# A change to a kernel

A Trainium2 kernel in raw Bass for eight cores. Each change is traced through the code before it is run; then its result is given, and at the end why.

## The inputs

From the reference program:

~~~python
D_MODEL = 1024
BATCH = 8
SEQ = 4096
DEPTH = 2
EPS = 1e-6
N_BRANCH = 4
BRANCH_WIDTH = D_MODEL // 2
GRID_W = 64
FNET_GROUPS = 4
FNET_GROUP_DIM = BRANCH_WIDTH // FNET_GROUPS
NAT_HEADS = 8
NAT_HEAD_DIM = BRANCH_WIDTH // NAT_HEADS
WIN_ROWS = 8
WIN_COLS = 16
CONV_WIDTH = 31
CONV_PAD = CONV_WIDTH // 2
CHUNK = 128
SGU_GROUPS = 4
SGU_GROUP_DIM = BRANCH_WIDTH // SGU_GROUPS
W_ = BRANCH_WIDTH
IN_SPLITS = (W_, 4 * W_, 6 * W_, 8 * W_, 12 * W_)
IN_COLS = 12 * W_ + N_BRANCH * D_MODEL
def setup_inputs(seed: int = 0) -> dict:
    key = jax.random.key(seed)
    ks = jax.random.split(key, 16)
    f32 = jnp.float32
    L, D, W = DEPTH, D_MODEL, BRANCH_WIDTH
    return {
        "x": jax.random.normal(ks[0], (BATCH, SEQ, D), f32),
        "norm_g": 1.0 + 0.02 * jax.random.normal(ks[1], (L, D), f32),
        "w_in": jax.random.normal(ks[2], (L, D, IN_COLS), f32) * D ** -0.5,
        "nat_rpb": 0.02 * jax.random.normal(ks[3], (L, NAT_HEADS, 2 * WIN_ROWS - 1, 2 * WIN_COLS - 1), f32),
        "conv_w": jax.random.normal(ks[4], (L, CONV_WIDTH, W), f32) * CONV_WIDTH ** -0.5,
        "conv_b": 0.01 * jax.random.normal(ks[5], (L, W), f32),
        "conv_ln_g": 1.0 + 0.02 * jax.random.normal(ks[6], (L, W), f32),
        "conv_ln_b": 0.01 * jax.random.normal(ks[7], (L, W), f32),
        "sgu_ln_g": 1.0 + 0.02 * jax.random.normal(ks[8], (L, W), f32),
        "sgu_ln_b": 0.01 * jax.random.normal(ks[9], (L, W), f32),
        "sgu_w": jax.random.normal(ks[10], (L, SGU_GROUPS, CHUNK, CHUNK), f32) * CHUNK ** -0.5,
        "sgu_b": 1.0 + 0.02 * jax.random.normal(ks[11], (L, SGU_GROUPS, CHUNK), f32),
        "w_branch": jax.random.normal(ks[12], (L, N_BRANCH, W, D), f32) * W ** -0.5,
        "w_out": jax.random.normal(ks[13], (L, D, D), f32) * D ** -0.5,
        "final_g": 1.0 + 0.02 * jax.random.normal(ks[14], (D,), f32),
    }
~~~

## The kernel

This version passes the check below. Parts that the changes do not touch are left out, as marked.

~~~python
import contextlib
import numpy as np
import ml_dtypes
import concourse.bass as bass
import concourse.mybir as mybir
from concourse.bass_utils import run_bass_kernel_spmd
F32 = mybir.dt.float32
BF16 = mybir.dt.bfloat16
AF = mybir.ActivationFunctionType
ALU = mybir.AluOpType
NPBF = ml_dtypes.bfloat16
T = 4096
D = 1024
W = 512
L = 2
EPS = 1e-6
def host_consts():
    c = {}
    c["ident"] = np.eye(128, dtype=np.float32).astype(NPBF)
# ... lines 20 to 22 left out
    c["cs128"] = np.concatenate([np.cos(ang) * s128, np.sin(ang) * s128], axis=1).astype(NPBF)
    t1 = np.arange(64)
    phi = 2 * np.pi * np.outer(t1, t1) / 64.0
    C, S = np.cos(phi) / 8.0, np.sin(phi) / 8.0
    f1 = np.zeros((128, 128), np.float64)
    f1[0:64, 0:64] = C
    f1[64:128, 0:64] = -S
    f1[0:64, 64:128] = S
    f1[64:128, 64:128] = C
    c["f1"] = f1.astype(NPBF)
# ... lines 33 to 36 left out
    dft = np.concatenate([np.cos(th) / 8.0, -np.sin(th) / 8.0], axis=0)
    c["dft"] = dft.reshape(128, 4096).astype(NPBF)
    c["ones512"] = np.full((128, 128), 1.0 / 512.0, np.float32).astype(NPBF)
    stk = np.zeros((128, 32), np.float32)
    stk[np.arange(128), np.arange(128) % 32] = 1
    c["stack32"] = stk
    c["neghalf"] = np.full((128, 4), -0.5, np.float32)
    return c
def conv_taps(w):
    w = np.concatenate([w, np.zeros((L, 1, W), np.float32)], axis=1)
# ... lines 47 to 54 left out
        for at, r0, k_row0, nrow in ((0, 24, 20, 16), (512, 0, 0, 12), (896, 56, 52, 12)):
# ... lines 56 to 71 left out
    def tick(self, name, key, by=1):
        self.n[name] = self.n.get(name, 0) + by
        self.count[name, key] = self.n[name]
        return by
# ... lines 76 to 79 left out
    def at(self, name, key):
        return 1 if self.first is None else self.first.count[name, key]
# ... lines 82 to 87 left out
def write(book):
# ... lines 89 to 91 left out
    x_in = din("x", [T, D])
    ng_in = din("norm_g_bc", [L, 128, D])
    fg_in = din("final_g_bc", [128, D])
    win_in = din("w_in", [L, D, 10240])
    wbr_in = din("w_branch", [L, 4 * W, D])
    wout_in = din("w_out", [L, D, D])
# ... lines 98 to 103 left out
    c_ident = din("c_ident", [128, 128], BF16)
    c_cs128 = din("c_cs128", [128, 256], BF16)
    c_f1 = din("c_f1", [128, 128], BF16)
    c_dft = din("c_dft", [128, 4096], BF16)
    c_ones512 = din("c_ones512", [128, 128], BF16)
    c_neghalf = din("c_neghalf", [128, 4])
    c_stack32 = din("c_stack32", [128, 32])
    out_t = nc.dram_tensor("out", [T, D], F32, kind="ExternalOutput")
# ... lines 112 to 120 left out
    thm_d = scratch("thm", [4 * D, T])
    ys_d = scratch("ys", [4 * W, T])
    x1_d = scratch("x1", [T, D], F32)
    stack = contextlib.ExitStack()
    NBF = 103 * 1024
    SB = stack.enter_context(nc.sbuf_tensor("sb", [128, NBF], BF16))
    SBF = SB.bitcast(F32)
    PSH = [stack.enter_context(nc.psum_tensor("ps%d" % i, [128, 512], F32)) for i in range(8)]
    PS = [p[:] for p in PSH]
    PSB = [p.bitcast(BF16)[:] for p in PSH]
    class Arena:
        def __init__(self, base=0):
            self.off = base
        def bf(self, n):
            o = self.off
            self.off += (n + 31) // 32 * 32
            assert self.off <= NBF, self.off
            return SB[:, o:o + n]
        def f32(self, n):
            o = self.off
            self.off += (2 * n + 31) // 32 * 32
            assert self.off <= NBF, self.off
            return SBF[:, o // 2:o // 2 + n]
    A0 = Arena()
    ident = A0.bf(128)
    cs128 = A0.bf(256)
    f1 = A0.bf(128)
    ones512 = A0.bf(128)
    neghalf = A0.f32(4)
    eps_t = A0.f32(1)
    dft = A0.bf(4096)
    dftv = dft.rearrange("p (a b) -> p a b", b=64)
    BASE = A0.off
    TOP0 = NBF - (16 * D + 8 * D + 32 * 512)
    TOPW = NBF - 16 * D
    _AT = Arena(TOP0)
    thm0 = _AT.bf(32 * 512).rearrange("p (j t) -> p j t", j=32)
    wo = _AT.bf(8 * D).rearrange("p (j d) -> p j d", j=8)
    wbr = _AT.bf(16 * D).rearrange("p (j d) -> p j d", j=16)
    zeros = wbr[:, 0, 0:64]
    A1 = Arena(BASE)
    hT = A1.bf(8 * T).rearrange("p (k t) -> p k t", k=8)
    AT0 = A1.off
    aT = A1.bf(4 * T).rearrange("p (g t) -> p g t", g=4)
    wbuf = [A1.bf(8 * 512).rearrange("p (k c) -> p k c", k=8) for _ in range(2)]
    SH = A1.off
    g_bc = A1.f32(D)
    xt = [A1.f32(D) for _ in range(8)]
    sqj = [A1.bf(D) for _ in range(4)]
    hb = [A1.bf(D) for _ in range(8)]
    ms = [A1.f32(4) for _ in range(2)]
    rstd = [A1.f32(4) for _ in range(2)]
    A3 = Arena(SH)
    stage = [A3.bf(T) for _ in range(2)]
    thb_ = [A3.bf(512) for _ in range(2)]
    vst = [A3.bf(512) for _ in range(4)]
    vsts_ = [A3.f32(6) for _ in range(4)]
    vmv = [A3.f32(2) for _ in range(4)]
    vve = [A3.f32(1) for _ in range(4)]
    rs3s = [A3.f32(1) for _ in range(4)]
    SH3 = A3.off
    A2 = Arena(A3.off)
    Qs = A2.bf(64 * 128)
    Ass = [A2.bf(128 * 64) for _ in range(2)]
    XW = 540
    A5 = Arena(NBF - 22112)
    X4s = [A5.bf(16 * XW).rearrange("p (g t) -> p g t", g=16) for _ in range(2)]
    taps = A5.bf(128 * 32).rearrange("p (j c) -> p j c", c=32)
    cws = A5.f32(128)
    stack32 = A5.f32(32)
    cv = [A5.f32(3) for _ in range(4)]
    hg = [A5.f32(1) for _ in range(4)]
    hbv = [A5.f32(1) for _ in range(4)]
# ... lines 194 to 236 left out
    def by_tile(out, src):
        return (out.rearrange("p (c r w) -> p r c w", c=4, r=8), src.rearrange("p (r c w) -> p r c w", c=4, r=8))
# ... lines 239 to 247 left out
    xt7 = [A7.f32(D) for _ in range(4)]
    sq7s = [A7.f32(D) for _ in range(2)]
    ms7s = [A7.f32(1) for _ in range(2)]
    rs7s = [A7.f32(1) for _ in range(2)]
    fg_bc = A7.f32(D)
# ... lines 253 to 259 left out
    S = Sems()
    tick, frees, at = book.tick, book.frees, book.at
    PHASES = 5
    xsrc = [x_in, x1_d]
# ... lines 264 to 300 left out
    def stage1_blocks(grp):
        return ([grp - 1] if grp >= 1 else []) + ([7] if grp == 7 else [])
    def evac_by(kind, idx, g, blk):
        return "dve" if blk % 2 == 0 else "act"
    with nc.Block() as block:
        @block.tensor
        def _(e):
            holder = [None] * 8
            turn = [0]
            side = [0]
            def bank(key, b=None, of=8):
                if b is None:
                    b = turn[0] % of
                    turn[0] = (b + 1) % of
                if holder[b] is not None:
                    name, v = book.freed(holder[b])
                    if name:
                        e.wait_ge(S[name], v)
                holder[b] = key
                book.put_bank(key, b)
                return b
            def side_bank(key):
                side[0] = (side[0] + 1) % 4
                return bank(key, 4 + side[0])
            def phase_end(p):
                e.drain().then_inc(S["phase_over"], 1)
                e.wait_ge(S["phase_over"], 5 * (p + 1))
            def zrows(l, idx, i):
                b = bank(("z", l, idx, 0, i), of=4)
                for k in range(8):
                    ins = e.matmul(PS[b], lhsT=hT[:, k, i * 128:(i + 1) * 128], rhs=wbuf[POS[idx] % 2][:, k, :],
                                   start=(k == 0), stop=(k == 7))
                ins.then_inc(S["projected"], tick("projected", (l, idx, 0, i)))
            def zgroup(l, idx, g, blk, of=4):
                b = bank(("z", l, idx, g, blk), of=of)
                wv, c0 = wbuf[POS[idx] % 2], g * 128
                if idx in (4, 5):
                    wv, c0 = wbuf[POS[4 + g // 2] % 2], (idx - 4) * 256 + g % 2 * 128
                for k in range(8):
# ... lines 340 to 346 stand in the diff
                e.wait_ge(S["weights_loaded0"], at("weights_loaded0", (l, 0)))
                for grp in range(8):
                    for i in range(grp * 4, grp * 4 + 4):
                        b = bank(("tr", l, i), 4 + i % 4)
                        e.wait_ge(S["h_scaled"], at("h_scaled", (l, i)))
                        for c in range(8):
                            ins = e.transpose(out=PSB[b][:, c * 128:(c + 1) * 128],
                                              in_=hb[i % 8][:, c * 128:(c + 1) * 128], identity=ident)
                        ins.then_inc(S["h_turned"], tick("h_turned", (l, i)))
                    for blk in stage1_blocks(grp):
                        e.wait_ge(S["hT_by_act"], at("hT_by_act", (l, 4 * blk + 2)))
                        e.wait_ge(S["hT_by_dve"], at("hT_by_dve", (l, 4 * blk + 3)))
                        for g in range(4):
                            zgroup(l, 0, g, blk, 4)
                phase_end(P0)
                def inputs():
                    for g in range(4):
                        if g % 2 == 0:
                            wn = "weights_loaded%d" % (POS[4 + g // 2] % 2)
                            e.wait_ge(S[wn], at(wn, (l, 4 + g // 2)))
                        for blk in range(8):
                            for idx in (4, 5):
                                zgroup(l, idx, g, blk)
                                yield
                    e.wait_ge(S["weights_loaded%d" % (POS[6] % 2)], at("weights_loaded%d" % (POS[6] % 2), (l, 6)))
                    for n in range(32):
                        zgroup(l, 6, n // 8, n % 8)
                        yield
                    e.wait_ge(S["weights_loaded%d" % (POS[7] % 2)], at("weights_loaded%d" % (POS[7] % 2), (l, 7)))
                    for i in range(32):
                        zrows(l, 7, i)
                        yield
                def fourier():
                    for g in range(4):
                        Qv = Qs.rearrange("p (t m) -> p t m", m=128)
                        Av = Ass[g % 2].rearrange("p (m k) -> p m k", k=64)
                        for tb in range(16):
                            b = side_bank(("f", l, g, tb))
                            for j in range(4):
                                lh = aT[:, g, tb * 4 + j:T:64]
                                e.matmul(PS[b][0:64, j * 128:(j + 1) * 128], lhsT=lh, rhs=cs128[:, 0:128], start=True, stop=True)
                                ins = e.matmul(PS[b][64:128, j * 128:(j + 1) * 128], lhsT=lh, rhs=cs128[:, 128:256],
                                               start=True, stop=True)
                            ins.then_inc(S["fourier_step"], tick("fourier_step", (l, g, tb)))
                            yield
                        e.wait_ge(S["fourier_by_dve"], at("fourier_by_dve", (l, g, 14)))
                        e.wait_ge(S["fourier_by_act"], at("fourier_by_act", (l, g, 15)))
                        for mb in range(16):
                            b = side_bank(("f", l, g, 16 + mb))
                            for j in range(8):
                                lh = Qv[:, :, mb * 8 + j]
                                e.matmul(PS[b][0:64, j * 64:(j + 1) * 64], lhsT=lh, rhs=f1[:, 0:64], start=True, stop=True)
                                ins = e.matmul(PS[b][64:128, j * 64:(j + 1) * 64], lhsT=lh, rhs=f1[:, 64:128], start=True, stop=True)
                            ins.then_inc(S["fourier_step"], tick("fourier_step", (l, g, 16 + mb)))
                            yield
                        e.wait_ge(S["fourier_by_dve"], at("fourier_by_dve", (l, g, 30)))
                        e.wait_ge(S["fourier_by_act"], at("fourier_by_act", (l, g, 31)))
                        for kb in range(8):
                            b = side_bank(("f", l, g, 32 + kb))
                            for j in range(8):
                                k1 = kb * 8 + j
                                ins = e.matmul(PS[b][:, j * 64:(j + 1) * 64], lhsT=Av[:, :, k1], rhs=dftv[:, k1, :],
                                               start=True, stop=True)
# ... lines 410 to 415 stand in the diff
                for kind, idx in CHUNKS:
                    wn = "weights_loaded%d" % (POS[idx] % 2)
                    e.wait_ge(S[wn], at(wn, (l, idx)))
                    for g in range(4):
                        for blk in range(8):
                            zgroup(l, idx, g, blk)
                phase_end(P0 + 1)
                def proj():
                    for idx in (11, 1, 2, 3, 9):
                        wn = "weights_loaded%d" % (POS[idx] % 2)
                        e.wait_ge(S[wn], at(wn, (l, idx)))
                        for n in range(32):
                            if idx == 3:
                                zrows(l, idx, n)
                            else:
                                zgroup(l, idx, n // 8, n % 8, 4)
                            yield
                def conv():
                    e.wait_ge(S["taps_built"], at("taps_built", l))
                    for blk in range(10):
                        for g in range(4):
                            if g == 0 and 1 <= blk <= 8:
                                e.wait_ge(S["conv_out"], at("conv_out", (l, blk - 1, 3)))
                                b = side_bank(("mean", l, blk - 1))
                                for c in range(4):
                                    ins = e.matmul(PS[b], lhsT=ones512, rhs=cxbs[(blk - 1) % 2][:, c, :], start=(c == 0), stop=(c == 3))
                                ins.then_inc(S["conv_mean_sum"], tick("conv_mean_sum", (l, blk - 1)))
                            if g == 1 and 1 <= blk <= 8:
                                e.wait_ge(S["conv_squared"], at("conv_squared", (l, blk - 1)))
                                b = side_bank(("sq", l, blk - 1))
                                for c in range(4):
                                    ins = e.matmul(PS[b], lhsT=ones512, rhs=sqb[:, c, :], start=(c == 0), stop=(c == 3))
                                ins.then_inc(S["conv_square_sum"], tick("conv_square_sum", (l, blk - 1)))
                            if blk < 8:
                                xn = "conv_x_loaded%d" % (blk % 2)
                                e.wait_ge(S[xn], at(xn, (l, blk, 3)))
# ... lines 452 to 490 left out
                def attention():
                    for s in range(131):
                        if s < 128:
# ... lines 494 to 513 left out
                            for h in range(2):
                                e.matmul(PS[4 + h][:, 0:nk], lhsT=ident, rhs=tab[:, 3 * h + KIND[c], at0:at0 + nk], start=False,
                                         stop=True).then_inc(S["scores"], tick("scores", (l, s, h)))
                        if 2 <= s < 130:
# ... lines 518 to 521 left out
                            for h in range(2):
                                for k in range(len(key_groups(j))):
                                    ins = e.transpose(out=PSB[b][:, (4 * h + k) * 128:(4 * h + k + 1) * 128],
                                                      in_=Ps[u % 3][h][:, k * 128:(k + 1) * 128], identity=ident)
# ... lines 526 to 547 left out
                    next(parts[part], None)
                phase_end(P0 + 3)
                turn[0] = 0
                e.wait_ge(S["merge_weights_loaded"], 16 * 2 * (l + 1))
                def outproj(blk):
                    mT = mTs[blk % 2]
                    e.wait_ge(S["merged"], at("merged", (l, blk, 7)))
                    for tt in range(4):
                        for hf in range(2):
                            b = bank(("o", l, blk, tt, hf))
                            for kd in range(8):
                                ins = e.matmul(PS[b], lhsT=mT[:, kd, tt * 128:(tt + 1) * 128],
                                               rhs=wo[:, kd, hf * 512:(hf + 1) * 512], start=(kd == 0), stop=(kd == 7))
                            ins.then_inc(S["out_projected"], tick("out_projected", (l, blk, tt, hf)))
                for blk in range(8):
                    ysb = ysbs[blk % 2]
                    e.wait_ge(S["ys_loaded%d" % (blk % 2)], at("ys_loaded%d" % (blk % 2), (l, blk, 1)))
                    for dg in range(8):
                        for n in range(4):
                            b = bank(("p", l, blk, dg, n))
                            for kc in range(4):
                                ins = e.matmul(PS[b], lhsT=wbr[:, n * 4 + kc, dg * 128:(dg + 1) * 128],
                                               rhs=ysb[:, n * 4 + kc, :], start=(kc == 0), stop=(kc == 3))
                            ins.then_inc(S["branch_projected"], tick("branch_projected", (l, blk, dg, n)))
                        if dg == 3 and blk > 0:
                            outproj(blk - 1)
                outproj(7)
                phase_end(P0 + 4)
        @block.scalar
        def _(e):
# ... lines 578 to 588 stand in the diff
                            e.wait_ge(S["mean_square"], at("mean_square", (l, grp - 2)))
                        if i >= 4:
# ... lines 591 to 596 stand in the diff
                        e.activation(out=hT[:, :, i * 128:(i + 1) * 128],
                                     in_=PSB[b][:, 0:1024].rearrange("p (k t) -> p k t", k=8), func=AF.Copy).then_inc(
                            S["hT_by_act"], frees("hT_by_act", (l, i), ("tr", l, i)))
                    for blk in stage1_blocks(grp):
                        for g in range(4):
                            if (g + blk) % 2 == 0:
                                e.wait_ge(S["projected"], at("projected", (l, 0, g, blk)))
                                e.activation(out=aT[:, g, bs512(blk)], in_=PS[book.bank(("z", l, 0, g, blk))],
                                             func=AF.Copy).then_inc(
                                    S["a_by_act"], frees("a_by_act", (l, g, blk), ("z", l, 0, g, blk)))
                phase_end(P0)
                def inputs():
                    for t in range(32):
                        yield
                        key = ("z", l, 5, t // 8, t % 8)
                        if t >= 2:
                            e.wait_ge(S["tanh_used"], at("tanh_used", (l, t - 2)))
                        e.wait_ge(S["projected"], at("projected", key[1:]))
                        e.activation(out=thb_[t % 2], in_=PS[book.bank(key)], func=AF.Tanh, scale=0.5).then_inc(
                            S["tanh_done"], frees("tanh_done", (l, t), key))
                        yield
                    for n in range(32):
                        g, blk = n // 8, n % 8
                        sb_ = stage_slot(6, g)
                        if blk == 0:
                            e.wait_ge(S["stage_stored%d" % sb_], at("stage_stored%d" % sb_, stage_prev(l, 6, g)))
                        if blk % 2 == 1:
                            key = ("z", l, 6, g, blk)
                            e.wait_ge(S["projected"], at("projected", key[1:]))
                            e.activation(out=stage[sb_][:, bs512(blk)], in_=PS[book.bank(key)], func=AF.Copy).then_inc(
                                S["stage_by_act"], frees("stage_by_act", key[1:], key))
                        yield
                def fourier():
                    for g in range(4):
                        As = Ass[g % 2]
                        for st in range(40):
                            if st % 2 == 1:
                                e.wait_ge(S["fourier_step"], at("fourier_step", (l, g, st)))
                                src = PS[book.bank(("f", l, g, st))]
# ... lines 636 to 639 left out
                                else:
                                    out = aT[:, g, :].rearrange("p (k2 k1) -> p k1 k2", k1=64)[:, (st - 32) * 8:(st - 31) * 8, :]
                                    src = src.rearrange("p (j k2) -> p j k2", k2=64)
                                e.activation(out=out, in_=src, func=AF.Copy).then_inc(
# ... lines 644 to 648 left out
                for kind, idx in CHUNKS:
                    for n in range(32):
# ... lines 651 to 654 left out
                        e.activation(out=thb_[t % 2], in_=PS[book.bank(key)], func=AF.Tanh, scale=0.5).then_inc(
                            S["tanh_done"], tick("tanh_done", (l, t)))
                phase_end(P0 + 1)
                def gate(idx, t0):
                    for n in range(32):
# ... lines 660 to 663 left out
                        e.activation(out=thb_[t % 2], in_=PS[book.bank(key)], func=AF.Tanh, scale=0.5).then_inc(
                            S["tanh_done"], tick("tanh_done", (l, t)))
                        yield
                def proj():
                    yield from gate(11, 96)
                    for idx in (1, 2):
                        for n in range(32):
# ... lines 671 to 674 left out
                            if blk % 2 == 1:
                                key = ("z", l, idx, g, blk)
                                e.wait_ge(S["projected"], at("projected", key[1:]))
                                out, src = stage[sb_][:, bs512(blk)], PS[book.bank(key)]
                                if idx == 1:
                                    out, src = by_tile(out, src)
                                e.activation(out=out, in_=src, func=AF.Copy, scale=(0.125 if idx == 1 else 1.0)).then_inc(
# ... lines 682 to 692 left out
                def conv():
                    e.wait_ge(S["conv_gains"], at("conv_gains", (l, 3)))
                    for blk in range(10):
                        for s in range(4):
                            if blk < 8:
# ... lines 698 to 702 left out
                                e.activation(out=cxbs[blk % 2][:, s, :], in_=PS[book.bank(("c", l, blk, s))], func=AF.Identity,
                                             scale=0.5, bias=cv[s][:, 0:1]).then_inc(
                                    S["conv_out"], frees("conv_out", (l, blk, s), ("c", l, blk, s)))
                            if s == 2 and 1 <= blk <= 8:
# ... lines 707 to 712 left out
                                e.activation(out=rstd5, in_=var5, func=AF.Exp, scale=-0.5).then_inc(
                                    S["conv_rstd"], tick("conv_rstd", (l, blk - 1)))
                            if s < 2 and blk >= 2:
                                for g in (2 * s, 2 * s + 1):
# ... lines 717 to 719 left out
                                    e.activation(out=th5s[g], in_=t5s[g], func=AF.Tanh, scale=hg[g], bias=hbv[g])
                                    e.activation(out=y5s[g], in_=t5s[g], func=AF.Identity, scale=hg[g], bias=hbv[g]).then_inc(
# ... lines 722 to 728 left out
                def logits():
                    for n in range(256):
# ... lines 731 to 736 left out
                        e.activation(out=stage[sb_][:, bs512(blk)], in_=PS[book.bank(key)], func=AF.Tanh, scale=0.5).then_inc(
# ... lines 738 to 763 left out
                        e.dma_start(out=ysbs[blk % 2][:, hf * 8:(hf + 1) * 8, :],
                                    in_=ys_d.ap()[hf * 1024:(hf + 1) * 1024, bs512(blk)].rearrange("(j p) t -> p j t", p=128)
                                    ).then_inc(S[ysn], tick(ysn, (l, blk, hf), 16))
                def outproj(blk):
                    for tt in range(4):
                        i = blk * 4 + tt
                        b2 = i % 2
                        if l == L - 1:
                            e.wait_ge(S["out_tile"], at("out_tile", (l, i, 1)))
                            if i >= 2:
                                e.wait_ge(S["out_mean_square"], at("out_mean_square", i - 2))
                            e.activation(out=sq7s[b2], in_=xt7[i % 4], func=AF.Square).then_inc(
                                S["out_squared"], tick("out_squared", i))
                            e.wait_ge(S["out_normed"], at("out_normed", i))
                        else:
                            e.wait_ge(S["out_tile"], at("out_tile", (l, i, 1)))
                        on = "out_stored%d" % (i % 4)
                        e.dma_start(out=xdst[l].ap()[i * 128:(i + 1) * 128, :], in_=xt7[i % 4]).then_inc(
                            S[on], tick(on, (l, i), 16))
                load_ys(0)
                for blk in range(8):
                    if blk + 1 < 8:
                        load_ys(blk + 1)
                    if blk > 0:
                        outproj(blk - 1)
                outproj(7)
                phase_end(P0 + 4)
        @block.vector
        def _(e):
            def phase_end(p):
                e.drain().then_inc(S["phase_over"], 1)
# ... lines 795 to 812 stand in the diff
                                      in_=PSB[4 + i % 4][:, 0:1024].rearrange("p (k t) -> p k t", k=8)).then_inc(
                            S["hT_by_dve"], frees("hT_by_dve", (l, i), ("tr", l, i)))
                    for blk in stage1_blocks(grp):
                        for g in range(4):
                            if (g + blk) % 2 == 1:
                                e.wait_ge(S["projected"], at("projected", (l, 0, g, blk)))
                                e.tensor_copy(out=aT[:, g, bs512(blk)], in_=PS[book.bank(("z", l, 0, g, blk))]).then_inc(
                                    S["a_by_dve"], frees("a_by_dve", (l, g, blk), ("z", l, 0, g, blk)))
                phase_end(P0)
                def inputs():
                    for t in range(32):
                        yield
                        g, blk = t // 8, t % 8
                        sb_ = stage_slot(4, g)
                        prev = stage_prev(l, 4, g)
                        if blk == 0 and prev:
                            e.wait_ge(S["stage_stored%d" % sb_], at("stage_stored%d" % sb_, prev))
                        key = ("z", l, 4, g, blk)
                        e.wait_ge(S["projected"], at("projected", key[1:]))
                        e.wait_ge(S["tanh_done"], at("tanh_done", (l, t)))
                        e.scalar_tensor_tensor(out=stage[sb_][:, bs512(blk)], in0=thb_[t % 2], scalar=1.0,
                                               in1=PS[book.bank(key)], op0=ALU.add, op1=ALU.mult).then_inc(
                            S["tanh_used"], frees("tanh_used", (l, t), key))
                        yield
                    for n in range(32):
                        g, blk = n // 8, n % 8
                        sb_ = stage_slot(6, g)
                        if blk == 0:
                            e.wait_ge(S["stage_stored%d" % sb_], at("stage_stored%d" % sb_, stage_prev(l, 6, g)))
                        if blk % 2 == 0:
# ... lines 843 to 867 left out
                def fourier():
                    for g in range(4):
                        As = Ass[g % 2]
                        for st in range(40):
                            if st % 2 == 0:
                                e.wait_ge(S["fourier_step"], at("fourier_step", (l, g, st)))
                                src = PS[book.bank(("f", l, g, st))]
# ... lines 875 to 878 left out
                                else:
                                    out = aT[:, g, :].rearrange("p (k2 k1) -> p k1 k2", k1=64)[:, (st - 32) * 8:(st - 31) * 8, :]
                                    src = src.rearrange("p (j k2) -> p j k2", k2=64)
                                e.tensor_copy(out=out, in_=src).then_inc(
# ... lines 883 to 917 left out
                def proj():
                    yield from gate(11, 96)
                    for idx in (1, 2):
                        for n in range(32):
# ... lines 922 to 925 left out
                            if blk % 2 == 0:
                                key = ("z", l, idx, g, blk)
                                e.wait_ge(S["projected"], at("projected", key[1:]))
                                out, src = stage[sb_][:, bs512(blk)], PS[book.bank(key)]
                                if idx == 1:
                                    out, src = by_tile(out, src)
                                e.tensor_scalar(out=out, in0=src, scalar1=(0.125 if idx == 1 else 1.0), scalar2=None,
# ... lines 933 to 1064 left out
                def outproj(blk):
                    for tt in range(4):
# ... lines 1067 to 1077 left out
                        if l == L - 1:
                            e.wait_ge(S["out_squared"], at("out_squared", i))
                            e.tensor_scalar(out=sq7s[b2], in0=sq7s[b2], scalar1=1.0 / D, scalar2=EPS, op0=ALU.mult, op1=ALU.add,
# ... lines 1081 to 1097 left out
                            pc += 1
                        e.wait_ge(S["branch_gated"], at("branch_gated", (l, pc - 1)))
                        e.tensor_tensor(out=tn[2], in0=tn[2], in1=tn[3], op=ALU.add).then_inc(
                            S["pair_sum"], tick("pair_sum", (l, blk, dg, 1)))
                        e.tensor_tensor(out=tn[0], in0=tn[0], in1=tn[1], op=ALU.add).then_inc(
                            S["pair_sum"], tick("pair_sum", (l, blk, dg, 0)))
                        if dg == 0 and blk >= 2:
                            e.wait_ge(S["out_projected"], at("out_projected", (l, blk - 2, 3, 1)))
                        e.wait_ge(S["pair_sum"], at("pair_sum", (l, blk, dg, 0)))
                        e.tensor_tensor(out=mT[:, dg, :], in0=tn[0], in1=tn[2], op=ALU.add).then_inc(
                            S["merged"], tick("merged", (l, blk, dg)))
                        if dg == 3 and blk > 0:
                            outproj(blk - 1)
                outproj(7)
                phase_end(P0 + 4)
        @block.gpsimd
        def _(e):
            def phase_end(p):
                e.drain().then_inc(S["phase_over"], 1)
                e.wait_ge(S["phase_over"], 5 * (p + 1))
            def load_w(l, idx):
                wn = "weights_loaded%d" % (POS[idx] % 2)
                if idx in (4, 5):
                    for half in range(2):
                        c0 = W_COLS[4 + half] + (idx - 4) * 256
                        e.dma_start(out=wbuf[POS[idx] % 2][:, :, half * 256:half * 256 + 256],
                                    in_=win_in.ap()[l][:, c0:c0 + 256].rearrange("(k p) c -> p k c", p=128)).then_inc(
                            S[wn], tick(wn, (l, idx), 16))
                    return
                e.dma_start(out=wbuf[POS[idx] % 2], in_=win_in.ap()[l][:, W_COLS[idx]:W_COLS[idx] + 512].rearrange(
# ... lines 1128 to 1138 stand in the diff
                        e.wait_ge(S["h_scaled"], at("h_scaled", (l, 4 * grp - 5)))
                    e.tensor_scalar(out=rstd[grp % 2], in0=ms[grp % 2], scalar1=1.0 / D, scalar2=EPS, op0=ALU.mult,
                                    op1=ALU.add).then_inc(S["mean_square"], tick("mean_square", (l, grp)))
                    e.wait_ge(S["mean_square"], at("mean_square", (l, grp)))
                    e.tensor_tensor(out=rstd[grp % 2], in0=rstd[grp % 2], in1=neghalf, op=ALU.pow).then_inc(
                        S["rstd"], tick("rstd", (l, grp)))
                phase_end(P0)
                load_w(l, 5)
                e.wait_ge(S["projected"], at("projected", (l, 5, 1, 7)))
                load_w(l, 6)
                e.wait_ge(S["projected"], at("projected", (l, 5, 3, 7)))
                load_w(l, 7)
                e.wait_ge(S["projected"], at("projected", (l, 6, 3, 7)))
                load_w(l, 8)
                for i in range(32):
                    e.wait_ge(S["v_moments"], at("v_moments", (l, i)))
                    e.tensor_scalar(out=vve[i % 4], in0=vmv[i % 4][:, 1:2], scalar1=EPS, scalar2=None, op0=ALU.add).then_inc(
                        S["v_eps"], tick("v_eps", (l, i)))
                    e.wait_ge(S["v_eps"], at("v_eps", (l, i)))
                    if i >= 4:
                        e.wait_ge(S["v_done"], at("v_done", (l, i - 4)))
                    e.tensor_tensor(out=rs3s[i % 4], in0=vve[i % 4], in1=neghalf[:, 0:1], op=ALU.pow).then_inc(
                        S["v_rstd"], tick("v_rstd", (l, i)))
                e.wait_ge(S["projected"], at("projected", chunk_end(l, 7)))
                load_w(l, 10)
                e.wait_ge(S["projected"], at("projected", chunk_end(l, 8)))
                load_w(l, 11)
                phase_end(P0 + 1)
                def proj():
                    for n in range(160):
# ... lines 1169 to 1208 left out
                def logits():
                    for n in range(256):
# ... lines 1211 to 1214 left out
                        if n == 80:
                            e.dma_start(out=wbr, in_=wbr_in.ap()[l].rearrange("(j p) d -> p j d", p=128)).then_inc(
# ... lines 1217 to 1227 left out
                                    S["probs_normed"], tick("probs_normed", (l, u, h)))
                        if s < 128:
                            hp, j, c = TILES[s]
                            if c == 1 and (hp, j) != (0, 0):
                                if j == 1 and hp < 3:
                                    e.wait_ge(S["scores"], at("scores", (l, hp * 32 + 3, 1)))
                                    load_table(hp + 1, 1)
                                elif j == 7 and hp < 3:
                                    e.wait_ge(S["scores"], at("scores", (l, hp * 32 + 27, 1)))
                                    load_table(hp + 1, 0)
                                elif j == 0:
                                    e.wait_ge(S["scores"], at("scores", (l, hp * 32 - 1, 1)))
                                    load_table(hp, 2)
                        yield
                for part in (1, 0, 2):
                    load_table(0, part)
                parts = {"logits": logits(), "attention": attention()}
                for part in MIX2:
                    next(parts[part], None)
                phase_end(P0 + 3)
                e.dma_start(out=wo, in_=wout_in.ap()[l].rearrange("(j p) d -> p j d", p=128)).then_inc(
                    S["merge_weights_loaded"], 16)
                if l == L - 1:
                    for i in range(32):
                        e.wait_ge(S["out_mean_square"], at("out_mean_square", i))
                        e.tensor_tensor(out=rs7s[i % 2], in0=ms7s[i % 2], in1=neghalf[:, 0:1], op=ALU.pow).then_inc(
                            S["out_rstd"], tick("out_rstd", i))
                phase_end(P0 + 4)
        @block.sync
        def _(e):
# ... lines 1258 to 1279 stand in the diff
                    if blk >= 2:
                        e.wait_ge(S["conv_sum"], at("conv_sum", (l, blk - 2, 3)))
                    for sh in range(4):
                        c0 = 16 + blk * 512 + sh - 15
                        e.dma_start(out=X4s[blk % 2][32 * sh:32 * sh + 32, :, :],
                                    in_=hc_d.ap()[:, c0:c0 + XW].rearrange("(g c) t -> c g t", c=32)).then_inc(
                            S[xn], tick(xn, (l, blk, sh), 16))
                for g in range(4):
                    e.wait_ge(S["tanh_used"], at("tanh_used", (l, 8 * g + 7)))
                    sn = "stage_stored%d" % stage_slot(4, g)
                    e.dma_start(out=hc_d.ap()[g * 128:(g + 1) * 128, 16:16 + T], in_=stage[stage_slot(4, g)]).then_inc(
                        S[sn], tick(sn, (l, 4, g), 16))
                for g in range(4):
                    e.wait_ge(S["stage_by_dve"], at("stage_by_dve", (l, 6, g, 6)))
                    e.wait_ge(S["stage_by_act"], at("stage_by_act", (l, 6, g, 7)))
                    sn = "stage_stored%d" % stage_slot(6, g)
                    e.dma_start(out=uT_d.ap()[g * 128:(g + 1) * 128, :], in_=stage[stage_slot(6, g)]).then_inc(
                        S[sn], tick(sn, (l, 6, g), 16))
                for i in range(32):
                    vn_ = "v_stored%d" % (i % 4)
                    e.wait_ge(S["v_done"], at("v_done", (l, i)))
                    e.dma_start(out=vn_d.ap()[i * 128:(i + 1) * 128, :], in_=vst[i % 4]).then_inc(
                        S[vn_], tick(vn_, (l, 7, i), 16))
                for kind, idx in CHUNKS:
                    dst, row0 = DST[idx]
                    if idx == 10:
                        for g in range(4):
                            sn = "stage_stored%d" % stage_slot(4, g)
                            e.wait_ge(S[sn], at(sn, (l, 4, g)))
                        e.dma_start(out=cws, in_=convw_in.ap()[l]).then_inc(S["conv_loaded"], 16)
# ... lines 1310 to 1434 left out
                def load_v(hp, qd):
                    vn_ = "v_loaded%d" % qd
                    src = vtok_d.ap()[qd * 1024:(qd + 1) * 1024, hp * 128:(hp + 1) * 128].rearrange(
                        "(r a w) d -> a w r d", r=4, a=4)
                    for c in range(4):
                        for a in range(4):
                            e.dma_start(out=vw[32 * a:32 * a + 32, 4 * qd:4 * qd + 4, c, :],
                                        in_=src[a, KEY_COL[c]:KEY_COL[c] + 32]).then_inc(S[vn_], tick(vn_, (l, hp, qd, c), 16))
# ... lines 1443 to 1516 left out
                def load_x(i):
                    b4 = i % 4
                    xn = "x7_loaded%d" % b4
                    if i >= 4:
                        e.wait_ge(S["out_stored%d" % b4], at("out_stored%d" % b4, (l, i - 4)))
                    e.dma_start(out=xt7[b4], in_=xsrc[l].ap()[i * 128:(i + 1) * 128, :]).then_inc(S[xn], tick(xn, (l, i), 16))
# ... lines 1523 to 1546 left out
def make_in_maps(inputs):
# ... lines 1548 to 1554 left out
    shared = {
        "norm_g_bc": bc(f(inputs["norm_g"])),
        "final_g_bc": np.ascontiguousarray(np.broadcast_to(f(inputs["final_g"])[None, :], (128, D))),
        "w_in": f(inputs["w_in"]),
        "w_branch": f(inputs["w_branch"]).reshape(L, 4 * W, D),
# ... lines 1560 to 1568 left out
        "c_ident": c["ident"], "c_cs128": c["cs128"], "c_f1": c["f1"], "c_dft": c["dft"],
        "c_ones512": c["ones512"], "c_neghalf": c["neghalf"], "c_stack32": c["stack32"],
# ... lines 1571 to 1581 left out
~~~

## The check

Each version is built for the chip and then run in the instruction-level simulator with its race detector on. The run must end, and the outputs must be finite and agree with the reference within bounds. A version can fail by a data race, a semaphore race, a deadlock, NaN or inf, wrong values, a read of memory that it has not written, or a refusal by the build. The simulator fills memory that was never written with NaN and refuses most reads of bytes that still belong to an earlier tile.

## Change 1, to the kernel above

~~~diff
--- before.py
+++ after.py
@@ -340,7 +340,7 @@
                     ins = e.matmul(PS[b], lhsT=wv[:, k, c0:c0 + 128],
                                    rhs=hT[:, k, bs512(blk)], start=(k == 0), stop=(k == 7))
                 ins.then_inc(S["projected"], tick("projected", (l, idx, g, blk)))
-            e.wait_ge(S["const_loaded"], 16 * 6)
+            e.wait_ge(S["const_loaded"], 16 * 2)
             for l in range(L):
                 P0 = l * PHASES
                 turn[0] = 0
@@ -410,6 +410,7 @@
                             ins.then_inc(S["fourier_step"], tick("fourier_step", (l, g, 32 + kb)))
                             yield
                 turn[0] = 0
+                e.wait_ge(S["tables_loaded"], 16 * 4)
                 parts = {"inputs": inputs(), "fourier": fourier()}
                 for part in FRONT:
                     next(parts[part], None)
@@ -578,11 +579,11 @@
             def phase_end(p):
                 e.drain().then_inc(S["phase_over"], 1)
                 e.wait_ge(S["phase_over"], 5 * (p + 1))
-            e.wait_ge(S["const_loaded"], 16 * 6)
+            e.wait_ge(S["const_loaded"], 16 * 2)
             e.wait_ge(S["eps_set"], 1)
             for l in range(L):
                 P0 = l * PHASES
-                for grp in range(8):
+                def squares(grp):
                     for i in range(grp * 4, grp * 4 + 4):
                         e.wait_ge(S["x_loaded%d" % (i % 8)], at("x_loaded%d" % (i % 8), (l, i)))
                         if i % 4 == 0 and grp >= 2:
@@ -591,6 +592,10 @@
                             e.wait_ge(S["x_squared"], at("x_squared", (l, i - 4)))
                         e.activation(out=sqj[i % 4], in_=xt[i % 8], func=AF.Square,
                                      accum_out=ms[grp % 2][:, i % 4:i % 4 + 1]).then_inc(S["x_squared"], tick("x_squared", (l, i)))
+                squares(0)
+                for grp in range(8):
+                    if grp < 7:
+                        squares(grp + 1)
                     for i in (grp * 4, grp * 4 + 2):
                         b = 4 + i % 4
                         e.wait_ge(S["h_turned"], at("h_turned", (l, i)))
@@ -795,18 +800,21 @@
                 e.wait_ge(S["phase_over"], 5 * (p + 1))
             e.memset(zeros, 0.0).then_inc(S["zeros_set"], 1)
             e.memset(eps_t, EPS).then_inc(S["eps_set"], 1)
-            e.wait_ge(S["const_loaded"], 16 * 6)
+            e.wait_ge(S["const_loaded"], 16 * 2)
             for l in range(L):
                 P0 = l * PHASES
                 e.wait_ge(S["norm_gain_loaded"], 16 * (l + 1))
-                for grp in range(8):
-                    tiles = range(grp * 4, grp * 4 + 4)
+                def scale(grp):
                     e.wait_ge(S["rstd"], at("rstd", (l, grp)))
-                    for i in tiles:
+                    for i in range(grp * 4, grp * 4 + 4):
                         if i >= 8:
                             e.wait_ge(S["h_turned"], at("h_turned", (l, i - 8)))
                         e.scalar_tensor_tensor(out=hb[i % 8], in0=xt[i % 8], scalar=rstd[grp % 2][:, i % 4:i % 4 + 1], in1=g_bc,
                                                op0=ALU.mult, op1=ALU.mult).then_inc(S["h_scaled"], tick("h_scaled", (l, i)))
+                scale(0)
+                for grp in range(8):
+                    if grp < 7:
+                        scale(grp + 1)
                     for i in (grp * 4 + 1, grp * 4 + 3):
                         e.wait_ge(S["h_turned"], at("h_turned", (l, i)))
                         e.tensor_copy(out=hT[:, :, i * 128:(i + 1) * 128],
@@ -1128,11 +1136,12 @@
                     "(k p) c -> p k c", p=128)).then_inc(S[wn], tick(wn, (l, idx), 16))
             def chunk_end(l, idx):
                 return (l, idx, 0, 31) if idx in (3, 7) else (l, idx, 3, 7)
-            e.wait_ge(S["const_loaded"], 16 * 6)
             for l in range(L):
                 P0 = l * PHASES
                 load_w(l, 0)
                 load_w(l, 4)
+                if l == 0:
+                    e.wait_ge(S["const_loaded"], 16 * 2)
                 for grp in range(8):
                     e.wait_ge(S["x_squared"], at("x_squared", (l, 4 * grp + 3)))
                     if grp >= 2:
@@ -1258,22 +1267,32 @@
             def phase_end(p):
                 e.drain().then_inc(S["phase_over"], 1)
                 e.wait_ge(S["phase_over"], 5 * (p + 1))
-            for ap, src in ((ident, c_ident), (cs128, c_cs128), (f1, c_f1),
-                            (ones512, c_ones512), (neghalf, c_neghalf), (dft, c_dft)):
+            def load_xn(l, i):
+                xn = "x_loaded%d" % (i % 8)
+                if i >= 8:
+                    e.wait_ge(S["h_scaled"], at("h_scaled", (l, i - 8)))
+                e.dma_start(out=xt[i % 8], in_=xsrc[l].ap()[i * 128:(i + 1) * 128, :]).then_inc(S[xn], tick(xn, (l, i), 16))
+            for i in range(4):
+                load_xn(0, i)
+            for ap, src in ((ident, c_ident), (neghalf, c_neghalf)):
                 e.dma_start(out=ap, in_=src.ap()).then_inc(S["const_loaded"], 16)
+            e.dma_start(out=g_bc, in_=ng_in.ap()[0]).then_inc(S["norm_gain_loaded"], 16)
+            for i in range(4, 8):
+                load_xn(0, i)
+            for ap, src in ((cs128, c_cs128), (f1, c_f1), (ones512, c_ones512), (dft, c_dft)):
+                e.dma_start(out=ap, in_=src.ap()).then_inc(S["tables_loaded"], 16)
             e.wait_ge(S["zeros_set"], 1)
             for g in range(4):
                 for c0, n in ((0, 16), (16 + T, 48)):
                     e.dma_start(out=hc_d.ap()[g * 128:(g + 1) * 128, c0:c0 + n], in_=zeros[:, 0:n]).then_inc(S["pad_stored"], 16)
-            e.wait_ge(S["pad_stored"], 16 * 8)
             for l in range(L):
                 P0 = l * PHASES
-                e.dma_start(out=g_bc, in_=ng_in.ap()[l]).then_inc(S["norm_gain_loaded"], 16)
-                for i in range(32):
-                    xn = "x_loaded%d" % (i % 8)
-                    if i >= 8:
-                        e.wait_ge(S["h_scaled"], at("h_scaled", (l, i - 8)))
-                    e.dma_start(out=xt[i % 8], in_=xsrc[l].ap()[i * 128:(i + 1) * 128, :]).then_inc(S[xn], tick(xn, (l, i), 16))
+                if l > 0:
+                    e.dma_start(out=g_bc, in_=ng_in.ap()[l]).then_inc(S["norm_gain_loaded"], 16)
+                for i in range(8 if l == 0 else 0, 32):
+                    load_xn(l, i)
+                if l == 0:
+                    e.wait_ge(S["pad_stored"], 16 * 8)
                 phase_end(P0)
                 def load_conv(blk):
                     xn = "conv_x_loaded%d" % (blk % 2)
~~~

### Trace

1. The hunks, in order.
   - PE start: the `const_loaded` wait drops from 96 to 32.
   - PE, before `inputs`/`fourier` run: new wait `tables_loaded` >= 64.
   - ACT: `const_loaded` 32. The squares move into `squares(grp)`, one group ahead of the `hT` copies. Touches `xt`, `sqj`, `ms`, `x_squared`, `mean_square`, banks 4 and 6.
   - DVE: `const_loaded` 32. The scaling moves into `scale(grp)`, one group ahead. Touches `hb`, `xt`, `rstd`, `g_bc`, `h_scaled`, `h_turned`, banks 5 and 7.
   - GpSimd: the `const_loaded` wait moves behind `load_w(0, 0)` and `load_w(0, 4)`.
   - SP: x tiles 0 to 7, two constants, `g_bc` and four tables are issued before the pad stores from `zeros`. The `pad_stored` wait moves from before the x loads to after them.

2. Constant counts. `const_loaded` now gets two DMAs of 16 (`ident`, `neghalf`), so 32 means both have landed. `tables_loaded` gets four (`cs128`, `f1`, `ones512`, `dft`), so 64 means all four. Both waits ask for the full total, which is the only value that the Trainium skill's DMA page accepts as "data landed". In phase 0 PE reads `ident` and GpSimd reads `neghalf`, each after 32. The printed reads of `cs128`, `f1`, `dft` and `ones512` are all on PE, in `fourier` and `conv`, behind the 64. At l = 1 the same wait is already met. The body of `Sems` is left out, so how the new name is created is not shown.

3. GpSimd's early `load_w`. Does it write anything still in use? `load_w(0, 0)` and `load_w(0, 4)` fill `wbuf`, which nothing accesses earlier in layer 0. PE waits on `weights_loaded0` before its first projection. The `neghalf` wait still precedes `ALU.pow`. Closed.

4. ACT one group ahead: can `squares` overrun a buffer?
   - First trips: `squares(0)`, then at grp = 0 `squares(1)`, which needs x tiles 4 to 7. SP issues those with no `h_scaled` wait.
   - grp = 1: `squares(2)` waits `mean_square` of group 0 before rewriting `ms[0]`, and x tiles 8 to 11, which need `h_scaled` 0 to 3 from `scale(0)`. DVE issues that first.
   - Last: grp = 6 runs `squares(7)`; grp = 7 runs only copies.

   The order of the `x_squared` ticks is unchanged, so `at(...)` values keep their meaning. Closed.

5. DVE one group ahead: can `scale(grp + 1)` wait on something behind it?
   - At grp = 1, `scale(2)` waits `rstd` 2. GpSimd at group 2 needs `x_squared` 11 (ACT, above) and `h_scaled` 3 (done).
   - It also waits `h_turned` 0 to 3 before rewriting `hb[0..3]`; PE's first group gives these from `scale(0)`.
   - PE group 1 then needs banks 4 to 7 freed by the copies of tiles 0 to 3, which ACT and DVE make at grp = 0, behind `squares(1)` and `scale(1)`; both are satisfiable.
   - Middle trip grp = 4: `scale(5)` needs `h_turned` 12 to 15, PE group 3. That group needs the copies of group 2 (iteration 2) and `h_scaled` 12 to 15 (`scale(3)`, iteration 2). All are earlier.
   - PE's projection of block grp - 1 follows the transposes of group grp and needs the copies of group grp - 1. DVE makes those after `scale(grp)`, while of the scaling calls the transposes need only `scale(grp)`.
   - The block 7 projection at grp = 7 needs the copies of tiles 28 to 31, which precede the evacuation waits.

   No cycle appears. `rstd[grp % 2]` is rewritten only after `h_scaled` of tile 4*grp - 5, the last tile of group grp - 2, so that holds too.

6. SP's x loads. `load_xn(0, 0..7)` fills the eight slots; tile 8 waits `h_scaled` 0. `h_scaled` implies `rstd`, which implies `x_squared`, so both readers of a slot have finished. The slot semaphores are one per in-flight tile. `g_bc` for l = 0 is loaded once, and l = 1 is guarded by `if l > 0`, so 16 * (l + 1) still fits. Closed.

7. The moved `pad_stored` wait. What did it protect? `zeros = wbr[:, 0, 0:64]` is not a buffer of its own; it lies in the top arena. Element addresses per partition:
   - `NBF` = 103 * 1024 = 105472. `TOP0` = 105472 - (16384 + 8192 + 16384) = 64512.
   - `thm0` 64512 to 80896, `wo` 80896 to 89088, `wbr` from 89088. So `zeros` is 89088 to 89152.
   - A0: 128 + 256 + 128 + 128 + 32 + 32 + 4096 gives `BASE` = 4800.
   - A1: `hT` to 37568, `aT` to 53952, `wbuf` to 62144 (`SH`), `g_bc` to 64192, `xt` to 80576, `sqj` to 84672, `hb` to 92864.
   - `hb[4]` starts at 84672 + 4 * 1024 = 88768 and ends at 89792.

   So `zeros` lies wholly inside `hb[4]`.

8. Is the write of `hb[4]` ordered after the pad DMAs' reads of `zeros`? The writer is DVE's `scalar_tensor_tensor(out=hb[i % 8], ...)` with i = 4, in `scale(1)`. Its guards are `norm_gain_loaded`, `const_loaded`, and `rstd` of group 1; the `h_turned` guard applies only for i >= 8.
   - `rstd` 1 comes from GpSimd after `x_squared` 7, from ACT after `x_loaded4` to `x_loaded7`.
   - Before the change, those loads were issued on SP behind `e.wait_ge(S["pad_stored"], 16 * 8)`, so the chain carried the finished pad reads to DVE.
   - After it, SP issues tiles 4 to 7 before the pad `dma_start` lines, and the only `pad_stored` wait shown follows tile 31.

   No guard in this chain depends on the pad stores.

9. Could queue order rescue it? The pad DMAs are issued after the x loads on the same queue, so even issue order does not put them before the loads. SP also waits `zeros_set` before them, which orders only the memset before the reads. The DMA page of the Trainium skill adds that DMAs through one engine are not ordered in completion; the semaphore is the ordering available. SP's wait for tile 12 (`h_scaled` 4) orders SP after DVE, not DVE after the pad reads. Nothing closes the question: the DMA read of 89088 to 89136 and the DVE write of `hb[4]` are unordered.

10. The consequence in values would be nonzero padding in `hc_d`, if the write came first. The memset of `zeros` and the later `hb[4]` write are both on DVE, with the eps, ACT and GpSimd chain between them, so that pair is not the fault.

11. Weighing. The pipelining of squares and scaling closes, as do the split constant counts. The one fault is the lost edge from the pad stores to the `hb[4]` write. It is missing on every schedule, and it arises in layer 0's second group, before any output exists for comparison. A race detector should report it first, as a data race in SBUF between the pad DMA and the vector engine.

Verdict before the run: it fails with a data race (chance of passing: 4 in 100).

### Result

The version failed with a data race.

~~~text
RaceCondition: Single-core race (core 0)
WRITE(sb) without proper synchronization with prior op READ(sb) that updates pad_stored to 112, but this WRITE only waited on pad_stored >= 0. The prior op is SDMA packets on HWDGE queue of SP (qSPDynamicHW) engines 0,1,2,3,4,5,6,7,8,9,10,11,12,13,14,15 (#21 on engine 0).
Prior Instruction I-44909 :  SP DMACopy out=[dt.bfloat16@hc_set+1597440:[[4160, 128], [1, 16]]] in=[dt.bfloat16@sb_set+89088:[[105472, 128], [1, 16]]] queue=qSPDynamicHW mode=Copy oob_is_err=True cce_op=AluOpType.bypass single_packet=False ant_dge_precooked=True  update:S[pad_stored]+=16
Current Instruction I-34603 : DVE TensorScalarPtr out=[dt.bfloat16@sb_set+88768:[[105472, 128], [1, 1024]]] in=[dt.float32@sb_set+36192:[[52736, 128], [1, 1024]], dt.float32@sb_set+46480:[[52736, 128], [1, 1]], dt.float32@sb_set+31072:[[52736, 128], [1, 1024]]] op0=AluOpType.mult reverse0=False op1=AluOpType.mult reverse1=False apply_transpose=False is_tensor_scalar_addr=False is_scalar_tensor_tensor=True is_tensor_tensor_scan=False negate_second_output=False  update:S[h_scaled]++1
~~~

## Trying a fix

Steps 7 to 9 found it: the read at 89088 is the seventh pad store (count 112), and the write at 88768 is hb[4]. The repair can make DVE wait for pad_stored 128 before that write; delaying the x loads would undo the change.

~~~diff
--- before.py
+++ after.py
@@ -810,4 +810,6 @@
                         if i >= 8:
                             e.wait_ge(S["h_turned"], at("h_turned", (l, i - 8)))
+                        if l == 0 and i == 4:
+                            e.wait_ge(S["pad_stored"], 16 * 8)
                         e.scalar_tensor_tensor(out=hb[i % 8], in0=xt[i % 8], scalar=rstd[grp % 2][:, i % 4:i % 4 + 1], in1=g_bc,
                                                op0=ALU.mult, op1=ALU.mult).then_inc(S["h_scaled"], tick("h_scaled", (l, i)))
~~~

Eight stores of 16 make 128, the full total, so every read of zeros has finished before hb[4] is written. No deadlock follows: SP reaches the stores after eight unguarded x loads and zeros_set, which DVE's first memset gives. Only layer 0, tile 4 waits, and SP keeps its own wait for hc_d. The remaining risk is a second fault in the reordered phase 0 or in left-out lines; steps 4 to 6 make that small. Chance of passing: 90 in 100.

The patched version passed the check.

The run confirms that waiting for `pad_stored` 128 before the layer 0 write of `hb[4]` removes the race; the patched version was not run on a chip. The patch cures the fault. It gives up one overlap: DVE's scaling of tile 4, and its work behind that, may wait for the pad stores. Another place is SP, with the pad stores and their wait ahead of tiles 4 to 7, at the price of holding those loads.

## Why change 1 failed

A compute engine's write must be ordered after an earlier DMA's read of the same bytes. That order can come from a wait on the DMA's completion semaphore, made by the writing engine itself or by another engine at the head of a chain that reaches the write. The rule comes from the message and the code.

In the original kernel SP executed `e.wait_ge(S["pad_stored"], 16 * 8)` before any x load, so the chain `x_loaded`, `x_squared`, `rstd` carried the finished pad reads to the write.

On a chip the hazard is real: the Trainium skill's overview says engines synchronize only through semaphores, so nonzero activations could reach the padding in `hc_d`. How often is not run.

The trace in hindsight. The forecast was right. Step 7 placed `zeros` inside `hb[4]`, and step 8 showed that no guard of the write depends on the pad stores; together they decided it. Two more operands of the message, `xt[4]` (36192 as float32, 72384 in bf16 elements) and `rstd[1]` (46480, 92960), confirm tile 4 of `scale(1)`. The result settles the missing edge. The patched version keeps the one-group lead and the split constant counts of steps 2 to 6, so those closings survive a run as well. Step 2 left the body of `Sems` open; the build accepted the new name.

To carry over. When a change moves a semaphore wait later or issues loads ahead of it, work out the addresses of the buffer that wait protected. Then check, for every write that overlaps it, under another name too, that some chain of waits still orders the write after the protected access.
